# A change to a kernel

A Trainium2 kernel in raw Bass for eight cores. Each change is traced through the code before it is run; then its result is given, and at the end why.

## The inputs

From the reference program:

~~~python
D_MODEL = 1024
BATCH = 1
SEQ = 512
DEPTH = 1
MEM_LEN = 256
EPS = 1e-6
M_HEADS = 4
M_INNER = 2 * D_MODEL
M_HD = M_INNER // M_HEADS
M_CONV = 4
M_CHUNK = 128
A_HEADS = 8
A_QK = D_MODEL // 16
A_V = 2 * A_QK
A_WIDTH = A_HEADS * A_V
Q_BLOCK = 128
X_HEADS = 4
X_HD = D_MODEL // X_HEADS
X_WIDTH = X_HEADS * X_HD
REL_BUCKETS = 32
REL_MAX_DIST = 128
D_FF = 2816
N_BRANCH = 3
IN_SIZES = [M_INNER, M_INNER, M_HEADS, M_HEADS,
            A_HEADS * 2 * A_QK, A_HEADS * 2 * A_QK, A_WIDTH,
            X_WIDTH, N_BRANCH * D_MODEL]
IN_WIDTH = sum(IN_SIZES)
IN_SPLITS = [int(s) for s in np.cumsum(IN_SIZES)[:-1]]
kernel_name = 'hybrid_mlstm_diffattn_xattn_block'
~~~

The reference program's inputs, by name, type and shape, before any split over the cores:

~~~text
x: float32 [1, 512, 1024]
mem: float32 [1, 256, 1024]
positions: int32 [512]
rel_bias: float32 [32, 8]
ffn1_norm: float32 [1, 1024]
ffn1_w_gu: float32 [1, 1024, 5632]
ffn1_w_down: float32 [1, 2816, 1024]
mix_norm: float32 [1, 1024]
mem_norm: float32 [1, 1024]
w_in: float32 [1, 1024, 11272]
b_if: float32 [1, 8]
b_gate: float32 [1, 3072]
m_conv_w: float32 [1, 4, 2048]
m_conv_b: float32 [1, 2048]
m_wq: float32 [1, 4, 512, 512]
m_wk: float32 [1, 4, 512, 512]
m_wv: float32 [1, 4, 512, 512]
m_head_norm: float32 [1, 2048]
a_lam_q1: float32 [1, 64]
a_lam_k1: float32 [1, 64]
a_lam_q2: float32 [1, 64]
a_lam_k2: float32 [1, 64]
a_head_norm: float32 [1, 1024]
w_mem_kv: float32 [1, 1024, 2048]
w_branch_m: float32 [1, 2048, 1024]
w_branch_a: float32 [1, 1024, 1024]
w_branch_x: float32 [1, 1024, 1024]
w_out: float32 [1, 1024, 1024]
ffn2_norm: float32 [1, 1024]
ffn2_w_gu: float32 [1, 1024, 5632]
ffn2_w_down: float32 [1, 2816, 1024]
final_norm: float32 [1024]
~~~

## The kernel

This version passes the check below. Parts that the changes do not touch are left out, as marked.

~~~python
from contextlib import ExitStack
import numpy as np
import concourse.bass as bass
from concourse import mybir
F32 = mybir.dt.float32
F32R = mybir.dt.float32r
BF16 = mybir.dt.bfloat16
I32 = mybir.dt.int32
ALU = mybir.AluOpType
ACT = mybir.ActivationFunctionType
AX = mybir.AxisListType
CORES = 8
P = 128
S = 512
Q = S // CORES
OWN = slice(S - Q, S)
D = 1024
KD = D // P
# ... lines 19 to 21 left out
COLS = 256
# ... lines 23 to 26 left out
M_HEADS = 4
M_INNER = 2 * D
M_HD = M_INNER // M_HEADS
MK = M_HD // P
XM = M_HEADS * MK
# ... lines 32 to 34 left out
X_HD = D // X_HEADS
# ... lines 36 to 38 left out
A_SCALE = A_QK ** -0.5
X_SCALE = X_HD ** -0.5
HIDE = -1e30
KEYS4 = S // 4
QSTEP = 16
BSTEPS = Q // QSTEP
HALF = D // 2
C_XM, C_O, C_IF = 0, M_INNER, 2 * M_INNER
C_QA = C_IF + 2 * M_HEADS
C_KA, C_VA, C_QX, C_G = C_QA + D, C_QA + 2 * D, C_QA + 3 * D, C_QA + 4 * D
F_ROW = 32
GU = F // COLS
PARTS = ((0, 4), (4, 8), (8, GU))
LAST = len(PARTS) - 1
MEM_UNITS = (5, 6, 8, 9)
# ... lines 54 to 60 stand in the diff
    if h + 1 < M_HEADS:
        return ("xm", 2 * (h + 1)), ("xm", 2 * (h + 1) + 1)
    return (("ka", 0), ("ka", 1)) if h + 1 == M_HEADS else (("ka", 2), ("ka", 3))
def next_fill(h):
    return fill_blocks(h + 1)[0] if h + 1 < M_HEADS else ("ka", 2)
def fill_shape(name):
    return name, f"w_{name[0]}", name[1], KD, COLS, True
def side_blocks(h):
    if h == QA_HEAD:
        return [(("qa", c), "w_qa", c, 2, D, False) for c in range(4)]
    return [(("g", GATE[h], c), "w_g", 4 * GATE[h] + c, 2, D, False) for c in range(4)]
def weight_blocks():
    order = []
    def split(name, tensor, index, kts=KD, cols=COLS):
# ... lines 75 to 80 stand in the diff
            split(("up1", i), "gu1", GU + i)
            if i + 1 < GU:
                split(("gate1", i + 1), "gu1", i + 1)
        for c in range(4):
            split(("down1", p, c), f"down1_{p}", c, 2 * (hi - lo))
    split(("if", 0), "w_if", 0, KD, P)
    order.append(fill_shape(("xm", 0)))
    for c in range(4):
        plain(("qx", c), "w_qx", c, 2, D)
    order.append(fill_shape(("xm", 1)))
    for h in range(X_HEADS):
        plain(("xk", h), "w_xk", h, 2, D)
    for h in range(M_HEADS):
        if h:
            plain(("wv", h - 1), "wv", h - 1, MK, M_HD)
        f0, f1 = fill_blocks(h)
        order.append(fill_shape(f0))
# ... lines 98 to 123 stand in the diff
    for i in range(GU + 2):
        if i < GU:
            for kh in range(2):
                plain(("gu2", i, kh), "gu2", 2 * i + kh, 4, 2 * COLS)
        if i >= 2:
            plain(("down2", i - 2), "down2", i - 2, 2, D)
    return order
BLOCKS = weight_blocks()
NUMBER = {b[0]: n for n, b in enumerate(BLOCKS)}
SPLIT = [n for n, b in enumerate(BLOCKS) if b[5]]
SPLIT_NO = {n: i for i, n in enumerate(SPLIT)}
HALVED = [b[0] for b in BLOCKS if b[0][0] in ("down1", "xm", "ka")]
HALF_NO = {name: i for i, name in enumerate(HALVED)}
def hi_slots():
    held = [-1] * HI_SLOTS
    out = []
    for i, n in enumerate(SPLIT):
        later = i - SPLIT_NO[NUMBER[("if", 0)]] - 1
        slot = (later % HI_SLOTS) if later < 0 else later % HI_LATER
        out.append((slot, held[slot]))
        held[slot] = n
    return out
# ... lines 146 to 152 stand in the diff
    held = [-1 if gate is None else NUMBER[gate] for _, gate in SLOTS]
    loads = [0] * len(SLOTS)
    out = []
    for n in range(len(BLOCKS)):
        slot = min((s for s in range(len(SLOTS)) if held[s] < n), key=lambda s: held[s])
        loads[slot] += 1 if n else 0
        out.append((slot, loads[slot], held[slot]))
        held[slot] = n
    return out
RING = ring()
TURNS = ["qx"] + [f"x{_h}" for _h in range(X_HEADS)]
for _h in range(M_HEADS):
    TURNS += [f"q{_h}"] + ([f"y{_h - 1}"] if _h else []) + [f"k{_h}"] + ([] if _h else ["yx"]) + (["qa"] if _h == QA_HEAD else []) + [f"p{_h}"]
TURNS += [f"y{M_HEADS - 1}"]
TURN = {n: i for i, n in enumerate(TURNS)}
ROWS = [n for n in TURNS if n[0] != "y" or n == "yx"]
ROW = {n: i for i, n in enumerate(ROWS)}
# ... lines 170 to 181 left out
def build_in(nc, t, ctx):
# ... lines 183 to 185 left out
    def at(name, kb, shape, dtype=F32):
        return nc.alloc_sbuf_tensor_at(name, shape, dtype, offset=base + int(kb * KB))
# ... lines 188 to 204 left out
    smalls = at("smalls", 116.5, [P, 64])
# ... lines 206 to 226 left out
    xo = at("xo", 200, [P, HALF])
    h_own = at("h_own", 202, [P, KD, Q])
    mem_tok = at("mem_tok", 120, [P, MT, D])
# ... lines 230 to 233 left out
    g_sig = at("g_sig", 0, [P, 3, HALF])
    ym = at("ym", 6, [P, XM, Q])
    q_x = at("q_x", 10, [P, KD, Q])
    yx = at("yx", 12, [P, KD, Q])
# ... lines 238 to 255 left out
    tok = [at(f"tok{i}", 96 + 2 * i, [P, HALF]) for i in range(2)]
    q_f = at("q_f", 100, [P, MK, Q])
    qk_f = at("qk_f", 101, [P, MK, Q])
    s_w = at("s_w", 102, [P, NT, Q])
    s_row = at("s_row", 110.5, [P, COLS])
    pv_f = at("pv_f", 103, [P, MK, Q])
    qa_bd = at("qa_bd", 104, [P, A_HEADS, P])
    o_f = at("o_f", 108, [P, COLS])
    y_t = at("y_t", 109, [P, COLS])
    junk = at("junk", 110, [P, COLS], BF16)
    ka = [at(f"ka{i}", 48 + 2 * i, [P, S]) for i in range(A_HEADS)]
    x_tok = at("x_tok", 64, [P, NT, D])
    bias_sb = [at(f"bias_sb{i}", 80 + 2 * i, [P, S]) for i in range(4)]
# ... lines 269 to 279 stand in the diff
    act2 = [at(f"act2_{i}", 110.5 + 0.5 * i, [P, P]) for i in range(2)]
    fin_gain = at("fin_gain", 14, [P, HALF])
    y_out = at("y_out", 0, [P, HALF])
    w_raw = [at(f"w_raw{i}", kb, [P, 2048]) for i, (kb, _) in enumerate(SLOTS)]
    w_lo = [at(f"w_lo{i}", kb, [P, 2048], F32R) for i, (kb, _) in enumerate(SLOTS)]
    w_hi = [at(f"w_hi{i}", 176 + 8 * i, [P, 2048], F32R) for i in range(HI_SLOTS)]
    ident = cst[:, C_IDENT:C_IDENT + P]
    ident_r = at("ident_r", 207, [P, P], F32R)
    fold = cst[:, C_FOLD:C_FOLD + P]
    stack = cst[:, C_FOLD:C_FOLD + Q]
    mask = cst[:, C_MASK:C_MASK + Q]
    bias_dram = nc.dram_tensor("bias_dram", [A_HEADS * 4, Q, KEYS4], F32, kind="Internal").ap()
    pair = [ctx.enter_context(nc.psum_tensor(f"pair{i}", [P, 2, S], F32)) for i in range(4)]
    def bank(b):
        return pair[b // 2][:, b % 2, :]
# ... lines 295 to 305 left out
    hi_made, lo_made, block_done, half_done = sem("hi_made"), sem("lo_made"), sem("block_done"), sem("half_done")
# ... lines 307 to 330 left out
    tok_made, y_tok_made, tok_turned, fm_made = sem("tok_made"), sem("y_tok_made"), sem("tok_turned"), sem("fm_made")
    xm_made, tap_made, conv_made, silu_made = sem("xm_made"), sem("tap_made"), sem("conv_made"), sem("silu_made")
    o_made, bg_loaded, g_added, g_sig_made = sem("o_made"), sem("bg_loaded"), sem("g_added"), sem("g_sig_made")
# ... lines 334 to 344 left out
    bm_used, bx_used = sem("bm_used"), sem("bx_used")
# ... lines 346 to 352 left out
    def done(engine, name):
        engine.wait_ge(block_done, NUMBER[name] + 1)
    def tile_done(engine, name, j):
        if j == 0:
            engine.wait_ge(half_done, HALF_NO[name] + 1)
        else:
            done(engine, name)
    @block.sync
    def _(sp):
# ... lines 362 to 368 left out
        for n, (name, tensor, index, kts, cols, _) in enumerate(BLOCKS):
# ... lines 370 to 374 left out
            sp.dma_start(w_raw[slot][:, 0:kts * cols].rearrange("p (k c) -> p k c", c=cols), t[tensor][index])\
# ... lines 376 to 378 left out
        for half in range(2):
# ... lines 380 to 383 left out
    def _(pool):
# ... lines 385 to 401 left out
        for half in range(2):
            pool.dma_start(g_sig[half_rows(half), :, :].rearrange("q b c -> q (b c)"),
                           t["b_gate"][half:half + 1, :].to_broadcast([Q, 3 * HALF])).then_inc(bg_loaded, 16)
        done(pool, ("xv", 3))
# ... lines 406 to 415 left out
        for half in range(2):
            pool.dma_start(fin_gain[half_rows(half), :], t["fin_gain"][half:half + 1, :].to_broadcast([Q, HALF]))\
# ... lines 418 to 421 left out
    def _(act):
        a = nc.scalar
        chain = [0]
        def link(ins):
            chain[0] += 1
            ins.then_inc(chain_a, 1)
            act.wait_ge(chain_a, chain[0])
        def hi(n):
# ... lines 430 to 438 left out
        def ahead(name):
            hi(SPLIT[SPLIT_NO[NUMBER[name]] + AHEAD])
        def hi_of(name):
            hi(NUMBER[name])
        def ln_table():
            link(a.activation(smalls[:, 49:50], eps_c[:, 0:1], ACT.Ln))
        def rsqrt_mean(count, out, ln, src, n):
            ln_table()
            act.wait_ge(norm_summed, count)
            link(a.activation(ln, src, ACT.Ln, bias=eps_c[:, 0:1], scale=1.0 / n))
            a.activation(out, ln, ACT.Exp, scale=-0.5).then_inc(root_made, 1)
        act.wait_ge(consts_made, 3)
        a.activation(smalls[:, 48:49], eps_c[:, 0:1], ACT.Square)
        act.wait_ge(gains_loaded, 16)
        def x_hi(k):
# ... lines 454 to 456 left out
            a.activation(h_hl[:, 0, k, :], xT[:, k, :], ACT.Copy, scale=pcol("ffn1_norm", k)).then_inc(x_hi_made, 1)
# ... lines 458 to 466 left out
        hi(1)
        for g in range(4):
            a.activation(sq[:, 2 * g:2 * g + 2, :], xT[:, 2 * g:2 * g + 2, :], ACT.Square).then_inc(sq_made, 1)
        rsqrt_mean(ROOT["ffn1"], rinv[:, :], lnv[:, :], bank(4), D)
# ... lines 471 to 475 left out
        def mem_rows(n):
            act.wait_ge(mem_turned, n + 1)
            a.activation(mem_tok[:, n // 2, n % 2 * HALF:(n % 2 + 1) * HALF], bank(6), ACT.Copy).then_inc(mem_tok_made, 1)
# ... lines 479 to 483 left out
        for p, (lo, hi_) in enumerate(PARTS):
            for i in range(lo, hi_):
# ... lines 486 to 491 left out
                a.activation(act_hl[:, 0, 2 * (i - lo):2 * (i - lo) + 2, :], act_f[:, :, :], ACT.Copy)\
                    .then_inc(act_hi_made, 1)
                if i == 1:
                    act.wait_ge(mem_loaded, 16)
                    a.activation(mem_sq[:, :, :], mem_f[:, :, :], ACT.Square).then_inc(mem_sq_made, 1)
                if i == 2:
                    rsqrt_mean(ROOT["mem"], mem_rinv, lnv[:, 0:MEM], bank(5)[:, 0:MEM], D)
                if i in MEM_UNITS:
                    mem_rows(MEM_UNITS.index(i))
# ... lines 501 to 504 left out
            for m in range(KD):
                if m % 2 == 0:
                    ahead(("down1", p, m // 2))
                if p == LAST:
                    act.wait_ge(x_added, p * KD + m + 1)
                    a.activation(h_hl[:, 0, m, :], xT[:, m, :], ACT.Copy, scale=pcol("mix_norm", m)).then_inc(h_hi_made, 1)
                    if m >= 3:
                        act.wait_ge(mix_sq_added, m - 2)
                    a.activation(sqb[m % 2][:, :] if m else sq_sum[:, :], xT[:, m, :], ACT.Square)\
                        .then_inc(mix_sq_made, 1)
        act.wait_ge(bias_stored, 64 * BSTEPS)
        rsqrt_mean(ROOT["mix"], mix_rinv[:, :], lnv[:, :], bank(2), D)
        act.wait_ge(xo_turned, 1)
        a.activation(xo[:, :], bank(6), ACT.Copy).then_inc(xo_made, 1)
        def rows(name, src):
            i = ROW[name]
            if i >= 2:
                act.wait_ge(tok_turned, TURN[ROWS[i - 2]] + 1)
            a.activation(tok[i % 2][:, 0:src.shape[1]], src, ACT.Copy).then_inc(tok_made, 1)
        def tap3(x):
            h, e = divmod(x, MK)
            act.wait_ge(xm_made, x + 1)
            a.activation(xc[h % 2][:, e, :], xm_f[h % 2][:, e, 3:3 + S], ACT.Identity, bias=pcol("m_conv_b", x),
                         scale=pcol("m_conv_w", 16 * 3 + x)).then_inc(tap_made, 1)
# ... lines 529 to 543 left out
        link(a.activation(g_a[:, :], g_a[:, :], ACT.Exp, scale=-1.0))
# ... lines 545 to 547 left out
        done(act, ("qx", 3))
# ... lines 549 to 554 left out
        for h in range(2):
            done(act, ("xk", h))
# ... lines 557 to 559 left out
        for h in range(2, X_HEADS):
            done(act, ("xk", h))
# ... lines 562 to 565 left out
        silu(3)
        def x_exps():
            act.wait_ge(x_max, 1)
            for p in range(2):
                ins = a.activation(p_x[:, p, :], bank(3)[:, p * MEM:(p + 1) * MEM], ACT.Exp,
                                   bias=smalls[:, 18 + p:19 + p], scale=X_SCALE, accum_out=smalls[:, 20 + p:21 + p])
            ins.then_inc(x_exp, 1)
        def x_turns():
            act.wait_ge(x_turned, 1)
            a.activation(x_T[:, :, :, :].rearrange("p a b c -> p (a b c)"), bank(3), ACT.Copy).then_inc(x_T_made, 1)
        def pm_copy(n):
            act.wait_ge(pm_summed, n + 1)
            a.activation(pm[n // 2][:, n % 2 * 2:n % 2 * 2 + 2, :],
                         bank(2 + n % 2).rearrange("p (k c) -> p k c", k=2), ACT.Copy).then_inc(pm_made, 1)
# ... lines 580 to 586 stand in the diff
            link(a.activation(smalls[:, 41:42], bank(7)[:, 386:387], ACT.Ln, bias=eps_c[:, 0:1], scale=1.0 / M_HD))
            a.activation(smalls[:, 42:43], smalls[:, 41:42], ACT.Exp, scale=-0.5).then_inc(rms_made, 1)
        for h in range(M_HEADS):
            f0, f1 = fill_blocks(h)
            more = h + 1 < M_HEADS
            x0 = MK * (h + 1)
            def after_tile(f, j):
                if more:
                    tap3(x0 + 2 * f + j)
            if h:
                act.wait_ge(pv_ready, h)
                rows(f"p{h - 1}", bank(6)[:, COLS:])
            after_tile(0, 0)
            if h:
# ... lines 601 to 608 left out
            done(act, ("wq", h))
# ... lines 610 to 612 left out
            done(act, ("o", h, 1))
            if h:
                act.wait_ge(y_tok_made, h)
            a.activation(o_f[:, :], bank(4)[:, 0:COLS], ACT.Sigmoid).then_inc(o_made, 1)
            if h == 0:
                x_turns()
                for n in range(4):
                    pm_copy(n)
            token_major(h, 0)
            done(act, ("wk", h))
            rows(f"k{h}", bank(5)[:, 0:COLS])
            token_major(h, 1)
            if h == 0:
                done(act, ("xv", 3))
                rows("yx", bank(3))
            hi_of(f1)
            token_major(h, 2)
            if h == QA_HEAD:
# ... lines 631 to 637 stand in the diff
            token_major(h, 3)
            act.wait_ge(scored, h + 1)
            a.activation(s_row[:, :], bank(6)[:, 0:COLS], ACT.Copy).then_inc(s_row_made, 1)
            if more:
                silu(x0 + 2)
            after_tile(1, 1)
            if more:
                silu(x0 + 3)
        def exps(e):
            act.wait_ge(a_shifted, e + 1)
            a.activation(probs[e % 2][:, :], probs[e % 2][:, :], ACT.Exp, bias=smalls[:, 8 + e % 2:9 + e % 2],
                         scale=A_SCALE, accum_out=smalls[:, 10 + e % 2:11 + e % 2]).then_inc(a_exp, 1)
        def x_tok_copy(i):
            act.wait_ge(xt2_summed, i + 1)
            st, c = divmod(i, 2)
            a.activation(x_tok[:, st, c * HALF:(c + 1) * HALF], bank(2 - i % 2 * 2), ACT.Copy,
                         scale=r_tok[:, st:st + 1]).then_inc(xt2_made, 1)
# ... lines 655 to 659 left out
        def a_rms(half):
            done(act, ("va", 2 * half + 1))
            sq2, ln2 = smalls[:, 24 + 2 * half:26 + 2 * half], smalls[:, 56 + 2 * half:58 + 2 * half]
            for j in range(2):
                ins = a.activation(junk[:, j * P:(j + 1) * P], bank(4 + half)[:, j * P:(j + 1) * P], ACT.Square,
# ... lines 665 to 667 left out
            link(a.activation(ln2, sq2, ACT.Ln, bias=eps_c[:, 0:1], scale=1.0 / P))
            a.activation(smalls[:, 28 + 2 * half:30 + 2 * half], ln2, ACT.Exp, scale=-0.5).then_inc(a_r_made, 1)
# ... lines 670 to 693 left out
        def mg_copy(n):
            act.wait_ge(mg_turned, n + 1)
            a.activation(mg[:, 4 * n:4 * n + 4, :], turned(6 + n), ACT.Copy).then_inc(mg_made, 1)
        def rms(first, out):
            for n in range(2):
                act.wait_ge(x2_made, first + n + 1)
                a.activation(m_t[:, quarter(n)], xo[:, quarter(n)], ACT.Square,
# ... lines 701 to 703 left out
            link(a.activation(smalls[:, 45:46], bank(7)[:, 386:387], ACT.Ln, bias=eps_c[:, 0:1], scale=1.0 / D))
            a.activation(out, smalls[:, 45:46], ACT.Exp, scale=-0.5).then_inc(root_made, 1)
# ... lines 706 to 712 left out
        for i in range(GU + 1):
            if i < GU:
                done(act, ("gu2", i, 1))
                if i >= 2:
                    act.wait_ge(act2_made, i - 1)
                a.activation(gs2[i % 2][:, :], bank(i % 2)[:, 0:P], ACT.Silu, scale=smalls[:, 46:47])\
# ... lines 719 to 723 left out
    def _(dve):
        v = nc.vector
        chain = [0]
        def link(ins):
            chain[0] += 1
            ins.then_inc(chain_d, 1)
            dve.wait_ge(chain_d, chain[0])
        def lo(n):
# ... lines 732 to 737 left out
        def ahead(name):
            lo(SPLIT[SPLIT_NO[NUMBER[name]] + AHEAD])
        def lo_of(name):
            lo(NUMBER[name])
        def cols_bc(cols, tiles):
            return cols.unsqueeze(2).to_broadcast([P, tiles, Q])
        def positions():
# ... lines 745 to 755 left out
            v.scalar_tensor_tensor(out=pos_r[:, :], in0=pos_hf[:, :], scalar=65536.0, in1=pos_lf[:, :], op0=ALU.mult,
                                   op1=ALU.add).then_inc(pos_made, 1)
# ... lines 758 to 797 left out
        def scale_gate(i):
            done(dve, ("gate1", i))
# ... lines 800 to 808 left out
        lo(1)
        for g in range(1, 4):
            dve.wait_ge(sq_made, g + 1)
            link(v.tensor_tensor(sq[:, 0:2, :], sq[:, 0:2, :], sq[:, 2 * g:2 * g + 2, :], ALU.add))
        v.tensor_tensor(sq[:, 0, :], sq[:, 0, :], sq[:, 1, :], ALU.add).then_inc(sq_added, 1)
# ... lines 814 to 817 left out
        def add_square(m):
# ... lines 819 to 821 left out
            v.tensor_tensor(sq_sum[:, :], sq_sum[:, :], sqb[m % 2][:, :], ALU.add).then_inc(mix_sq_added, 1)
        for p, (first, last) in enumerate(PARTS):
            for i in range(first, last):
# ... lines 825 to 831 left out
                done(dve, ("up1", i))
# ... lines 833 to 839 left out
                if i == 1:
                    dve.wait_ge(mem_sq_made, 1)
                    for n in (4, 2, 1):
                        ins = v.tensor_tensor(mem_sq[:, 0:n, :], mem_sq[:, 0:n, :], mem_sq[:, n:2 * n, :], ALU.add)
# ... lines 844 to 856 left out
            for m in range(KD):
# ... lines 858 to 860 left out
                v.scalar_tensor_tensor(out=xT[:, m, :], in0=bank(4 + m % 4), scalar=0.5, in1=xT[:, m, :],
                                       op0=ALU.mult, op1=ALU.add).then_inc(x_added, 1)
# ... lines 863 to 872 left out
        link(v.tensor_scalar(g_pen[:, :], valid[0:M_HEADS, :], -1.0, -HIDE, ALU.add, ALU.mult))
# ... lines 874 to 884 left out
        def taps(x):
            h, e = divmod(x, MK)
            dve.wait_ge(tap_made, x + 1)
            for tap in range(3):
                ins = v.scalar_tensor_tensor(out=xc[h % 2][:, e, :], in0=xm_f[h % 2][:, e, tap:tap + S],
                                             scalar=pcol("m_conv_w", 16 * tap + x), in1=xc[h % 2][:, e, :],
                                             op0=ALU.mult, op1=ALU.add)
# ... lines 892 to 894 left out
        def turned_copy(name, dst, b=7, tiles=MK):
            dve.wait_ge(tok_turned, TURN[name] + 1)
            v.tensor_copy(dst, turned(b, tiles)).then_inc(fm_made, 1)
        xm_copy(0)
        done(dve, ("if", 0))
# ... lines 900 to 904 left out
        link(v.scalar_tensor_tensor(out=g_a[:, :], in0=g_f[:, :], scalar=0.0, in1=g_a[:, :], op0=ALU.min,
                                    op1=ALU.subtract))
        link(v.tensor_tensor(g_a[:, :], g_a[:, :], g_val[:, :], ALU.mult))
        link(v.tensor_tensor_scan(g_b[:, :], one_row[:, :], g_a[:, :], 0.0, ALU.mult, ALU.add))
        link(v.tensor_tensor(g_i[:, :], g_i[:, :], g_b[:, :], ALU.subtract))
        link(v.tensor_tensor(g_i[:, :], g_i[:, :], g_pen[:, :], ALU.add))
# ... lines 911 to 931 left out
        for h in range(M_HEADS):
            for st in range(NT):
                src, c = bank(6)[:, h * Q:(h + 1) * Q], tokc[:, st, h:h + 1]
                if st < NT - 1:
                    ins = v.tensor_scalar(wT[:, h, st, :], src, c, None, ALU.add)
                else:
                    ins = v.scalar_tensor_tensor(out=wT[:, h, st, :], in0=src, scalar=c, in1=mask, op0=ALU.add,
                                                 op1=ALU.add)
        ins.then_inc(w_arg, 1)
        link(v.tensor_tensor(smalls[:, 6:7], smalls[:, 3:4], smalls[:, 2:3], ALU.subtract))
        link(v.tensor_scalar(lamc[Q:P, :], smalls[Q:P, 6:7], -LAM_INIT, None, ALU.add))
# ... lines 943 to 953 left out
        def yx_copy():
            dve.wait_ge(tok_turned, TURN["yx"] + 1)
            for p in range(2):
                ins = v.tensor_copy(yx[:, 4 * p:4 * p + 4, :].rearrange("p (a j) q -> p j a q", a=2),
                                    bank(7)[:, p * MEM:(p + 1) * MEM].rearrange("p (j a q) -> p j a q", j=2, a=2))
            ins.then_inc(fm_made, 1)
        def pv_copy(h):
            dve.wait_ge(pv_ready, h + 1)
            den, d = bank(7)[:, 384:385], smalls[:, 38:39]
            link(v.scalar_tensor_tensor(out=d, in0=den, scalar=-1.0, in1=em_c[:, h:h + 1], op0=ALU.mult, op1=ALU.max))
            link(v.tensor_tensor(d, den, d, ALU.max))
            v.reciprocal(smalls[:, 36:37], d).then_inc(den_made, 1)
            turned_copy(f"p{h}", pv_f[:, :, :])
        def y_tok(h):
            dve.wait_ge(o_made, h + 1)
# ... lines 969 to 975 stand in the diff
            v.tensor_tensor(ym[:, MK * h:MK * (h + 1), :], turned(7), cols_bc(pcol("m_head_norm", MK * h, MK), MK),
                            ALU.mult).then_inc(fm_made, 1)
        def qa_copy():
            dve.wait_ge(zeros_made, 1)
            dve.wait_ge(tok_turned, TURN["qa"] + 1)
            for half in range(2):
                r = half_rows(half)
                ins = v.tensor_copy(qa_bd[r, :, r], turned(7, A_HEADS)[r])
            ins.then_inc(fm_made, 1)
        def ka_copy(e):
            tile_done(dve, ("ka", e // 2), e % 2)
            v.tensor_tensor(ka[e][:, :], bank(e % 2), mix_rinv[:, :], ALU.mult).then_inc(ka_made, 1)
        for h in range(M_HEADS):
# ... lines 989 to 1016 left out
            if h != QA_HEAD:
                if h == 0:
                    dve.wait_ge(bg_loaded, 32)
                b = GATE[h]
                done(dve, ("g", b, 3))
                v.tensor_tensor(g_sig[:, b, :], bank(4), g_sig[:, b, :], ALU.add).then_inc(g_added, 1)
# ... lines 1023 to 1027 left out
                taps(x0 + 2)
            else:
                ka_copy(2)
            dve.wait_ge(s_turned, h + 1)
            if h == 0:
                dve.wait_ge(w_made, 1)
            for half in range(2):
                st = slice(2 * half, 2 * half + 2)
                keys = bank(6)[:, COLS:].rearrange("p (j a q) -> p a j q", a=2, q=Q)[:, half]
                ins = v.scalar_tensor_tensor(out=s_w[:, st, :], in0=keys, scalar=M_SCALE, in1=wT[:, h, st, :],
                                             op0=ALU.mult, op1=ALU.mult)
            ins.then_inc(sw_made, 1)
            if more:
                xm_copy(x0 + 3)
# ... lines 1042 to 1047 stand in the diff
            if e >= 2:
                dve.wait_ge(a_turned, e - 1)
            top = smalls[:, 12 + e % 2:13 + e % 2]
            link(v.tensor_tensor_reduce(probs[e % 2][:, :], bank(4 + e % 2), bias_sb[e % 4][:, :], 1.0, HIDE * 10,
                                        ALU.add, ALU.max, top))
            v.tensor_scalar(smalls[:, 8 + e % 2:9 + e % 2], top, -A_SCALE, None, ALU.mult).then_inc(a_shifted, 1)
        def mix(e):
            dve.wait_ge(a_exp, e + 1)
            r = smalls[:, 14 + e % 2:15 + e % 2]
            link(v.reciprocal(r, smalls[:, 10 + e % 2:11 + e % 2]))
            link(v.tensor_tensor(r, r, lamc[:, :], ALU.mult))
            v.tensor_scalar(probs[e % 2][:, :], probs[e % 2][:, :], r, None, ALU.mult).then_inc(a_mixed, 1)
        def a_sum(e):
            dve.wait_ge(a_turned, e + 1)
            two = bank(6 + e % 2).rearrange("p (k a q) -> p k a q", a=2, q=Q)
            v.tensor_reduce(a_T[e // 4][:, :, e % 4, :], two.rearrange("p k a q -> p k q a"), AX.X, ALU.add)\
                .then_inc(a_T_made, 1)
        def a_norm(half):
            dve.wait_ge(a_r_made, half + 1)
            rr = smalls[:, 28 + 2 * half:30 + 2 * half].unsqueeze(2).to_broadcast([P, 2, P])
            v.tensor_tensor(a_row[half][:, :].rearrange("p (j c) -> p j c", c=P),
                            bank(4 + half)[:, 0:COLS].rearrange("p (j c) -> p j c", c=P), rr, ALU.mult)\
                .then_inc(a_row_made, 1)
# ... lines 1071 to 1081 left out
        y_tok(M_HEADS - 1)
        mix(0)
        mix(1)
        ka_copy(6)
        y_m(M_HEADS - 1)
        ka_copy(7)
        for e in range(0, A_HEADS, 2):
            if e:
                mix(e)
                mix(e + 1)
            a_sum(e)
            a_sum(e + 1)
            if e + 2 < A_HEADS:
                shift(e + 2)
# ... lines 1096 to 1112 stand in the diff
            v.tensor_tensor(merged[:, c], merged[:, c], m_t[:, c], ALU.add).then_inc(merged_made, 1)
        done(dve, ("out", 3))
        for n in range(2):
            v.tensor_tensor(xo[:, quarter(n)], bank(4)[:, quarter(n)], xo[:, quarter(n)], ALU.add).then_inc(x2_made, 1)
        for n in range(2):
            tiles = slice(4 * n, 4 * n + 4)
            dve.wait_ge(n_turned, n + 1)
            v.tensor_tensor(n_f[:, tiles, :], turned(6 + n), cols_bc(pcol("ffn2_norm", 4 * n, 4), 4), ALU.mult)\
                .then_inc(n_ready, 1)
        dve.wait_ge(root_made, ROOT["ffn2"])
        for i in range(GU):
            dve.wait_ge(g2_silu, i + 1)
            if i >= 2:
                dve.wait_ge(act2_turned, i - 1)
            v.scalar_tensor_tensor(out=act2[i % 2][:, :], in0=bank(i % 2)[:, P:2 * P], scalar=smalls[:, 46:47],
                                   in1=gs2[i % 2][:, :], op0=ALU.mult, op1=ALU.mult).then_inc(act2_made, 1)
        done(dve, ("down2", GU - 1))
        dve.wait_ge(x2_made, 2)
        for n in range(2):
            c = quarter(n)
            v.scalar_tensor_tensor(out=xo[:, c], in0=bank(5)[:, c], scalar=0.5, in1=xo[:, c], op0=ALU.mult,
                                   op1=ALU.add).then_inc(x2_made, 1)
# ... lines 1135 to 1140 left out
    def _(pe):
# ... lines 1142 to 1153 left out
        def own(name, out, x, k0=0, first=True, last=True, heads=None):
            n = NUMBER[name]
            kts, cols = BLOCKS[n][3:5]
            slot, loads, _ = RING[n]
            pe.wait_ge(raw_loaded[slot], 16 * loads)
            w = w_raw[slot][:, 0:kts * cols].rearrange("p (k h c) -> p k h c", k=kts, h=2)
            for k in range(kts):
                for half in range(2):
                    tile = x(k0 + k) if heads is None else x[:, k, heads + half, :]
                    ins = mm(out[half_rows(half), :], tile, w[:, k, half, :], start=first and k == 0,
                             stop=last and k == kts - 1, tile_position=(0, half * Q))
            ins.then_inc(block_done, 1)
        def h_tile(k):
            return h_own[:, k, :]
        def turn(name):
            n = TURN[name]
            if name[0] == "y" and name != "yx":
                pe.wait_ge(y_tok_made, int(name[1]) + 1)
                src = y_t
            else:
                if name[0] == "p":
                    pe.wait_ge(den_made, int(name[1]) + 1)
                pe.wait_ge(tok_made, ROW[name] + 1)
                src = tok[ROW[name] % 2]
            if n:
                pe.wait_ge(fm_made, n)
            for j in range(4 if name in ("qx", "qa", "yx") or name[0] == "x" else 2):
# ... lines 1181 to 1255 left out
        for p, (lo, hi) in enumerate(PARTS):
            for i in range(lo, hi):
# ... lines 1258 to 1263 left out
                elif i < BSTEPS:
# ... lines 1265 to 1268 left out
                if i in MEM_UNITS:
                    mem_turn(MEM_UNITS.index(i))
# ... lines 1271 to 1274 left out
            def act_tile(k):
                pe.wait_ge(act_ready, lo + k // 2 + 1)
            for m in range(KD):
# ... lines 1278 to 1282 left out
                elif m == 2:
# ... lines 1284 to 1288 left out
                elif m > 1:
# ... lines 1290 to 1322 left out
        for c in range(4):
            own(("qx", c), bank(3), h_tile, 2 * c, c == 0, c == 3)
# ... lines 1325 to 1327 left out
        def xk_block(h):
            if h == 0:
                pe.wait_ge(fm_made, TURN["qx"] + 1)
            elif h == 1:
                pe.wait_ge(root_made, ROOT["mix"])
            else:
                pe.wait_ge(tok_made, ROW[f"x{h - 2}"] + 1)
            own(("xk", h), bank(3 - h % 2), lambda k: q_x[:, 2 * h + k, :])
# ... lines 1336 to 1357 left out
        def x_scores():
            pe.wait_ge(fm_made, TURN["x3"] + 1)
            pe.wait_ge(tok_made, ROW["x3"] + 1)
# ... lines 1361 to 1391 left out
            w = w_raw[slot][:, :].rearrange("p (k h c) -> p k h c", k=4, h=2)
            for k in range(4):
                for half in range(2):
                    e = 2 * p + half
                    ins = mm(bank(3)[half_rows(half), p * X_HD:(p + 1) * X_HD], pm[k0 // 4][:, k, e * Q:(e + 1) * Q],
                             w[:, k, half, :], start=k0 + k == 0, stop=k0 + k == KD - 1, tile_position=(0, half * Q))
            ins.then_inc(block_done, 1)
        def token_major(h, st):
            n = NT * h + st
            if n:
                pe.wait_ge(xt_made, n)
            for e in range(MK):
                ins = nc.tensor.transpose(bank(2)[:, e * P:(e + 1) * P],
# ... lines 1405 to 1417 stand in the diff
                    xm_tile(MK * (h + 1) + 2 * f + j, late)
                else:
                    ka_tile(2 * f + j, late)
            fill_tile(0, 0, lambda: turn(f"p{h - 1}" if h else "x2"))
            if h:
                head_num(h - 1)
            else:
                turn("x3")
            fill_tile(0, 1)
            if h:
                head_fold(h - 1)
            else:
                x_scores()
            pe.wait_ge(silu_made, MK * (h + 1))
            if h == 0:
                pe.wait_ge(w_arg, 1)
            own(("wq", h), bank(5)[:, 0:COLS], lambda k: xc[h % 2][:, k, OWN])
            if h and h - 1 != QA_HEAD:
                pe.wait_ge(g_sig_made, h)
            own(("o", h, 0), bank(4)[:, 0:COLS], h_tile, 0, True, False)
            if h == 0:
                x_turn()
            turn(f"q{h}")
            own(("o", h, 1), bank(4)[:, 0:COLS], h_tile, 4, False, True)
            if h == 0:
# ... lines 1443 to 1448 stand in the diff
            if h:
                turn(f"y{h - 1}")
            token_major(h, 1)
# ... lines 1452 to 1457 stand in the diff
                    turn(f"k{h}")
                    token_major(h, 2)
# ... lines 1460 to 1465 stand in the diff
            for k in range(MK):
                for half in range(2):
                    ins = mm(bank(6)[half_rows(half), 0:COLS], qk_f[:, k, :],
                             xc[h % 2][:, k, half * COLS:(half + 1) * COLS], start=k == 0, stop=k == MK - 1,
                             tile_position=(0, half * Q))
            ins.then_inc(scored, 1)
            def turn_scores():
                pe.wait_ge(s_row_made, h + 1)
                for j in range(2):
                    ins = nc.tensor.transpose(bank(6)[:, COLS + j * P:COLS + (j + 1) * P], s_row[:, j * P:(j + 1) * P],
# ... lines 1476 to 1481 stand in the diff
            for st in range(NT):
                x_rows = xm_tok[:, st, :].rearrange("p (j a c) -> p a j c", a=2, c=P)
                for half in range(2):
                    mm(pv[half_rows(half), :, :], s_w[:, st, :], x_rows[:, half], start=st == 0, stop=st == NT - 1,
                       tile_position=(0, half * Q))
            for st in range(NT):
                for half in range(2):
                    ins = mm(bank(7)[half_rows(half), 384:385], s_w[:, st, :], ones[:, 0:1], start=st == 0,
                             stop=st == NT - 1, tile_position=(0, half * Q))
            ins.then_inc(pv_ready, 1)
        def scores(e):
            pe.wait_ge(ka_made, e + 1)
            if e == 0:
                pe.wait_ge(fm_made, TURN["qa"] + 1)
                pe.wait_ge(g_sig_made, 3)
# ... lines 1497 to 1499 left out
        def turn_probs(e):
# ... lines 1501 to 1503 left out
            elif e == 1:
                pe.wait_ge(fm_made, TURN[f"y{M_HEADS - 1}"] + 1)
# ... lines 1506 to 1508 left out
        def turn_x(i):
            st, c = divmod(i, 2)
            if i >= 2:
                pe.wait_ge(xt2_made, i - 1)
            elif i == 1:
                pe.wait_ge(ka_made, 7)
            for j in range(4):
                for part in range(2):
                    ins = mm(bank(2 - i % 2 * 2)[:, j * P:(j + 1) * P],
                             h_hl[:, part, 4 * c + j, st * P:(st + 1) * P], ident_r[:, :], start=part == 0, stop=part == 1)
            ins.then_inc(xt2_summed, 1)
        def mix_x(n):
            half, p = divmod(n, 4)
            pe.wait_ge(a_T_made, 4 * half + 4)
            pe.wait_ge(ka_made, A_HEADS)
            pe.wait_ge(xt2_made, 8)
            if n >= 2:
                pe.wait_ge(xa_made, n - 1)
            for j in range(2):
                k = 2 * p + j
                for st in range(NT):
                    ins = mm(bank(1 - n % 2)[:, j * COLS:(j + 1) * COLS], x_tok[:, st, k * P:(k + 1) * P],
                             a_T[half][:, st, :, :].rearrange("p h q -> p (h q)"), start=st == 0, stop=st == NT - 1)
            ins.then_inc(xa_summed, 1)
        def va_block(half, j):
            pe.wait_ge(xa_made, 4 * half + 4)
            pe.wait_ge(a_shifted, 7 + half)
            own(("va", 2 * half + j), bank(4 + half)[:, j * P:(j + 1) * P], xa[half], heads=2 * j)
        def turn_heads(half):
            pe.wait_ge(a_row_made, half + 1)
            pe.wait_ge(a_T_made, A_HEADS)
# ... lines 1540 to 1553 stand in the diff
        head_fold(M_HEADS - 1)
        scores(0)
# ... lines 1556 to 1605 stand in the diff
        def turn_rows(b, src, n):
            for j in range(2):
                c = n * COLS + j * P
                ins = nc.tensor.transpose(bank(b)[:, j * P:(j + 1) * P], src[:, c:c + P], ident)
            return ins
        for n in range(2):
            pe.wait_ge(merged_made, n + 1)
            turn_rows(6 + n, merged, n).then_inc(mg_turned, 1)
        for c in range(4):
            if c % 2 == 0:
                pe.wait_ge(mg_made, c // 2 + 1)
            own(("out", c), bank(4), lambda k: mg[:, k, :], 2 * c, c == 0, c == 3)
        for n in range(2):
# ... lines 1619 to 1630 left out
        for i in range(GU + 2):
            if i < GU:
                if i >= 2:
                    pe.wait_ge(act2_made, i - 1)
                for kh in range(2):
                    if i == 0:
                        pe.wait_ge(n_ready, kh + 1)
                    own(("gu2", i, kh), bank(i % 2)[:, 0:2 * P], lambda k: n_f[:, k, :], 4 * kh, kh == 0, kh == 1)
# ... lines 1639 to 1642 left out
            if i >= 2:
                pe.wait_ge(act2_ready, i - 1)
                own(("down2", i - 2), bank(5), lambda k: act2_T[:, k, :], 2 * (i - 2), i == 2, i == GU + 1)
# ... lines 1646 to 1665 left out
def constants():
    slot, q = np.arange(P)[:, None], np.arange(Q)[None, :]
    eye, own = np.eye(P, dtype=np.float32), np.eye(Q, dtype=np.float32)
    hidden = np.where(slot <= P - Q + q, 0.0, HIDE).astype(np.float32)
    return np.concatenate([eye, np.tile(own, (2, 2)), hidden], axis=1)
def layer_arrays(a):
    w_in = a["w_in"]
    gates = np.zeros((D, P), np.float32)
    gates[:, 0:M_HEADS] = w_in[:, C_IF:C_IF + M_HEADS]
    gates[:, F_ROW:F_ROW + M_HEADS] = w_in[:, C_IF + M_HEADS:C_QA]
    gu2 = a["ffn2_w_gu"].reshape(D, 2, GU, 2, P).transpose(0, 2, 3, 1, 4).reshape(D, GU, 2 * COLS)
    w_o = w_in[:, C_O:C_IF].reshape(D, M_HEADS, M_HD)
    w_g = w_in[:, C_G:].reshape(D, 3, D)
    out = {
        "gu1": column_blocks(a["ffn1_w_gu"], COLS),
        "gu2": np.concatenate([own_blocks(gu2[:, i], 4) for i in range(GU)]),
        "w_xk": np.concatenate([own_blocks(halved(w.T), 2) for w in np.split(a["w_mem_kv"][:, 0:D], X_HEADS, axis=1)]),
        "w_xv": np.concatenate([own_blocks(w, 4) for w in np.split(a["w_mem_kv"][:, D:], 2, axis=1)]),
# ... lines 1684 to 1688 left out
        "w_va": np.concatenate([own_blocks(w, KD) for w in np.split(w_in[:, C_VA:C_QX], 4, axis=1)]),
        "w_qx": own_blocks(halved(w_in[:, C_QX:C_G]), 2),
        "wq": head_blocks(a["m_wq"]), "wk": head_blocks(a["m_wk"].transpose(0, 2, 1)), "wv": head_blocks(a["m_wv"]),
        "w_bm": own_blocks(halved(a["w_branch_m"]), 2), "w_ba": own_blocks(halved(a["w_branch_a"]), 2),
# ... lines 1693 to 1697 left out
    for p, (lo, hi) in enumerate(PARTS):
        out[f"down1_{p}"] = column_blocks(a["ffn1_w_down"][lo * COLS:hi * COLS], COLS)
    out["par"] = np.concatenate([a[name].reshape(-1, P).T for name in PAR], axis=1)
    out["cst"] = constants()
    out["b_gate"] = halved(a["b_gate"].reshape(3, D)).reshape(3, 2, HALF).transpose(1, 0, 2).reshape(2, 3 * HALF)
    out["fin_gain"] = halved(a["final_norm"].reshape(1, D)).reshape(2, HALF)
# ... lines 1704 to 1706 left out
    before = np.concatenate([rb[0:1], rb[:-1]])
# ... lines 1708 to 1716 left out
def kernel(**inputs):
# ... lines 1718 to 1729 left out
    t["out"] = nc.dram_tensor("out", (Q, D), F32, kind="ExternalOutput").ap()
    build(nc, t)
    r = _run(nc, [{f"in_{n}": x for n, x in m.items()} for m in maps], core_ids=list(range(CORES)))
    rows = [r.results[core]["out"] for core in range(CORES)]
    return np.concatenate(rows).reshape(1, S, D)
~~~

## The check

Each version is built for the chip and then run in the instruction-level simulator with its race detector on. The run must end, and the outputs must be finite and agree with the reference within bounds. A version can fail by a data race, a semaphore race, a deadlock, NaN or inf, wrong values, a read of memory that it has not written, or a refusal by the build. The simulator fills memory that was never written with NaN and refuses most reads of bytes that still belong to an earlier tile.

## Change 1, to the kernel above

~~~diff
--- before.py
+++ after.py
@@ -54,7 +54,11 @@
 X_PARTS = ((0, 1), (1, 2), (2, 4), (4, 6), (6, 8))
 AHEAD = 2
 QA_HEAD = 2
-GATE = {0: 0, 1: 1, 3: 2}
+GATE = {0: 2, 1: 0, 3: 1}
+BRANCH = {1: [("bx", c) for c in range(4)], 2: [("bm", 0), None, ("bm", 1)], 3: [("bm", m) for m in range(2, 6)]}
+def branch_at(h, place):
+    names = BRANCH.get(h, [])
+    return names[place] if place < len(names) else None
 HI_SLOTS, HI_LATER = 3, 2
 ROOT = {name: i + 1 for i, name in enumerate(("ffn1", "mem", "mix", "ffn2", "final"))}
 def fill_blocks(h):
@@ -75,6 +79,10 @@
         order.append((name, tensor, index, kts, cols, True))
     def plain(name, tensor, index, kts, cols):
         order.append((name, tensor, index, kts, cols, False))
+    def branch(h, place):
+        name = branch_at(h, place)
+        if name:
+            plain(name, f"w_{name[0]}", name[1], 2, D)
     split(("gate1", 0), "gu1", 0)
     for p, (lo, hi) in enumerate(PARTS):
         for i in range(lo, hi):
@@ -98,26 +106,23 @@
         plain(("wq", h), "wq", h, MK, M_HD)
         for c in range(2):
             plain(("o", h, c), "w_o", 2 * h + c, 4, M_HD)
+        branch(h, 0)
         plain(("wk", h), "wk", h, MK, M_HD)
+        branch(h, 1)
         if h == 0:
             for c in range(4):
                 plain(("xv", c), "w_xv", c, 4, 2 * X_HD)
         order.extend(side_blocks(h))
+        branch(h, 2)
         order.append(fill_shape(f1))
+        branch(h, 3)
     plain(("wv", M_HEADS - 1), "wv", M_HEADS - 1, MK, M_HD)
     for name in fill_blocks(M_HEADS):
         order.append(fill_shape(name))
-    def values(half):
-        for c in (2 * half, 2 * half + 1):
-            plain(("va", c), "w_va", c, KD, COLS)
-    def branch(name, lo, hi):
-        for c in range(lo, hi):
-            plain((name, c), f"w_{name}", c, 2, D)
-    branch("bm", 0, 5)
-    values(0)
-    branch("bm", 5, 8)
-    values(1)
-    branch("bx", 0, 4)
+    for half in range(2):
+        plain(("va", 2 * half), "w_va", 2 * half, KD, COLS)
+        plain(("va", 2 * half + 1), "w_va", 2 * half + 1, KD, COLS)
+        plain(("bm", 6 + half), "w_bm", 6 + half, 2, D)
     for name in ("ba", "out"):
         for c in range(4):
             plain((name, c), f"w_{name}", c, 2, D)
@@ -146,7 +151,7 @@
 HI = hi_slots()
 SLOTS = ([(144 + 8 * i, None) for i in range(4)] + [(136, ("up1", 3)), (192, ("if", 0))]
          + [(128, ("wq", 0)), (120, ("wk", 0))] + [(176 + 8 * i, ("ka", 3)) for i in range(2)]
-         + [(16 + 8 * i, ("bm", 1)) for i in range(4)]
+         + [(16 + 8 * i, ("va", 0)) for i in range(4)]
          + [(80, ("va", 0)), (88, ("va", 0)), (48, ("va", 1)), (64, ("va", 2)), (72, ("va", 2)), (96, ("va", 2)),
             (56, ("va", 3))])
 def ring():
@@ -269,11 +274,11 @@
     probs = [at(f"probs{i}", 88 + 2 * i, [P, S]) for i in range(2)]
     a_T = [at(f"a_T{i}", 92 + 4 * i, [P, NT, 4, Q]) for i in range(2)]
     xa = [at(f"xa{i}", 48 + 8 * i, [P, KD, 4, Q]) for i in range(2)]
-    a_row = [at(f"a_row{i}", 10 + i, [P, COLS]) for i in range(2)]
+    a_row = [at(f"a_row{i}", 12 + i, [P, COLS]) for i in range(2)]
     ya = at("ya", 108, [P, A_HEADS, Q])
-    merged = at("merged", 6, [P, HALF])
+    merged = at("merged", 10, [P, HALF])
     m_t = at("m_t", 8, [P, HALF])
-    mg = at("mg", 10, [P, KD, Q])
+    mg = at("mg", 6, [P, KD, Q])
     n_f = at("n_f", 12, [P, KD, Q])
     act2_T = at("act2_T", 104, [P, KF, Q])
     gs2 = [at(f"gs2_{i}", 109.5 + 0.5 * i, [P, P]) for i in range(2)]
@@ -580,7 +585,7 @@
         def head_sq(h):
             done(act, ("wv", h))
             act.wait_ge(den_made, h + 1)
-            a.activation(junk[:, :], bank(3)[:, 0:COLS], ACT.Square, scale=smalls[:, 36:37],
+            a.activation(junk[:, :], bank(6)[:, 0:COLS], ACT.Square, scale=smalls[:, 36:37],
                          accum_out=smalls[:, 40:41]).then_inc(y_sq_made, 1)
         def head_rms(h):
             act.wait_ge(y_folded, h + 1)
@@ -631,7 +636,7 @@
                 done(act, ("qa", 3))
                 rows("qa", bank(4))
             else:
-                act.wait_ge(g_added, GATE[h] + 1)
+                act.wait_ge(g_added, list(GATE).index(h) + 1)
                 a.activation(g_sig[:, GATE[h], :], g_sig[:, GATE[h], :], ACT.Sigmoid).then_inc(g_sig_made, 1)
             hi_of(next_fill(h))
             after_tile(1, 0)
@@ -969,7 +974,7 @@
             dve.wait_ge(rms_made, h + 1)
             rr = smalls[:, 37:38]
             link(v.tensor_tensor(rr, smalls[:, 36:37], smalls[:, 42:43], ALU.mult))
-            v.scalar_tensor_tensor(out=y_t[:, :], in0=bank(3)[:, 0:COLS], scalar=rr, in1=o_f[:, :], op0=ALU.mult,
+            v.scalar_tensor_tensor(out=y_t[:, :], in0=bank(6)[:, 0:COLS], scalar=rr, in1=o_f[:, :], op0=ALU.mult,
                                    op1=ALU.mult).then_inc(y_tok_made, 1)
         def y_m(h):
             dve.wait_ge(tok_turned, TURN[f"y{h}"] + 1)
@@ -1042,6 +1047,10 @@
                 taps(x0 + 3)
             else:
                 ka_copy(3)
+            if h == 1:
+                dve.wait_ge(g_sig_made, 1)
+                done(dve, ("bx", 3))
+                v.tensor_tensor(merged[:, :], bank(3), g_sig[:, 2, :], ALU.mult).then_inc(bx_used, 1)
         def shift(e):
             dve.wait_ge(a_scored, e + 1)
             dve.wait_ge(bias_loaded[e % 4], 32 * (e // 4 + 1))
@@ -1096,17 +1105,15 @@
                 shift(e + 3)
         a_norm(0)
         ya_copy(0)
+        a_norm(1)
         dve.wait_ge(g_sig_made, 3)
         done(dve, ("bm", 7))
-        v.tensor_tensor(merged[:, :], bank(3), g_sig[:, 0, :], ALU.mult).then_inc(bm_used, 1)
-        a_norm(1)
+        link(v.tensor_tensor(m_t[:, :], bank(3), g_sig[:, 0, :], ALU.mult))
+        dve.wait_ge(bx_used, 1)
+        v.tensor_tensor(merged[:, :], merged[:, :], m_t[:, :], ALU.add).then_inc(bm_used, 1)
         ya_copy(1)
-        done(dve, ("bx", 3))
-        link(v.tensor_tensor(m_t[:, :], bank(2), g_sig[:, 2, :], ALU.mult))
+        done(dve, ("ba", 3))
         dve.wait_ge(bm_used, 1)
-        v.tensor_tensor(merged[:, :], merged[:, :], m_t[:, :], ALU.add).then_inc(bx_used, 1)
-        done(dve, ("ba", 3))
-        dve.wait_ge(bx_used, 1)
         for n in range(2):
             c = quarter(n)
             link(v.tensor_tensor(m_t[:, c], bank(1)[:, c], g_sig[:, 1, c], ALU.mult))
@@ -1405,13 +1412,26 @@
                                           xm_f[h % 2][:, e, 3 + st * P:3 + (st + 1) * P], ident)
             ins.then_inc(xt_turned, 1)
         def head_num(h):
-            if h == 0:
-                pe.wait_ge(tok_made, ROW["yx"] + 1)
             pe.wait_ge(fm_made, TURN[f"p{h}"] + 1)
-            own(("wv", h), bank(3)[:, 0:COLS], lambda k: pv_f[:, k, :])
+            own(("wv", h), bank(6)[:, 0:COLS], lambda k: pv_f[:, k, :])
         def head_fold(h):
             pe.wait_ge(y_sq_made, h + 1)
             mm(bank(7)[:, 386:387], fold, smalls[:, 40:41], start=True, stop=True).then_inc(y_folded, 1)
+        def branch(h, place):
+            name = branch_at(h, place)
+            if name and name[0] == "bx":
+                c = name[1]
+                if c == 0:
+                    pe.wait_ge(fm_made, TURN["yx"] + 1)
+                own(name, bank(3), lambda k: yx[:, k, :], 2 * c, c == 0, c == 3)
+            elif name:
+                bm_block(name[1])
+        def bm_block(m):
+            if m == 0:
+                pe.wait_ge(bx_used, 1)
+            if m % 2 == 0:
+                pe.wait_ge(fm_made, TURN[f"y{m // 2}"] + 1)
+            own(("bm", m), bank(3), lambda k: ym[:, k, :], 2 * m, m == 0, m == 7)
         for h in range(M_HEADS):
             def fill_tile(f, j, late=None):
                 if h + 1 < M_HEADS:
@@ -1443,6 +1463,7 @@
                 for n in range(4):
                     pm_sum(n)
                 pe.wait_ge(pm_made, 3)
+            branch(h, 0)
             token_major(h, 0)
             pe.wait_ge(fm_made, TURN[f"q{h}"] + 1)
             own(("wk", h), bank(5)[:, 0:COLS], lambda k: q_f[:, k, :])
@@ -1452,6 +1473,7 @@
             if h == 0:
                 for c in range(4):
                     xv_block(c)
+            branch(h, 1)
             pe.wait_ge(o_made, h + 1)
             for c, b in enumerate(side_blocks(h)):
                 if c == 2:
@@ -1460,6 +1482,7 @@
                 if c == 3 and h == 0:
                     turn("yx")
                 own(b[0], bank(4), h_tile, 2 * c, c == 0, c == 3)
+            branch(h, 2)
             fill_tile(1, 0, (lambda: turn("qa")) if h == QA_HEAD else None)
             token_major(h, 3)
             pe.wait_ge(fm_made, TURN[f"k{h}"] + 1)
@@ -1476,6 +1499,7 @@
                                               ident)
                 ins.then_inc(s_turned, 1)
             fill_tile(1, 1, turn_scores)
+            branch(h, 3)
             pe.wait_ge(sw_made, h + 1)
             pe.wait_ge(xt_made, NT * (h + 1))
             pv = bank(6)[:, COLS:].rearrange("p (j c) -> p j c", c=P)
@@ -1540,14 +1564,6 @@
             for j in range(2):
                 ins = nc.tensor.transpose(bank(6 + half)[:, j * P:(j + 1) * P], a_row[half][:, j * P:(j + 1) * P], ident)
             ins.then_inc(ya_turned, 1)
-        def bm_block(m):
-            if m == 0:
-                pe.wait_ge(y_tok_made, M_HEADS)
-            elif m == 6:
-                pe.wait_ge(fm_made, TURN[f"y{M_HEADS - 1}"] + 1)
-            own(("bm", m), bank(3), lambda k: ym[:, k, :], 2 * m, m == 0, m == 7)
-        def bx_block(c):
-            own(("bx", c), bank(2), lambda k: yx[:, k, :], 2 * c, c == 0, c == 3)
         ka_tile(4, lambda: turn(f"p{M_HEADS - 1}"))
         head_num(M_HEADS - 1)
         ka_tile(5)
@@ -1556,50 +1572,42 @@
         scores(1)
         ka_tile(6)
         turn(f"y{M_HEADS - 1}")
+        turn_x(0)
         ka_tile(7)
         turn_probs(0)
         turn_probs(1)
         scores(2)
         scores(3)
-        for i in range(4):
+        for i in range(1, 8):
             turn_x(i)
-        bm_block(0)
         turn_probs(2)
         turn_probs(3)
         scores(4)
         scores(5)
-        for i in range(4, 8):
-            turn_x(i)
-        bm_block(1)
         mix_x(0)
+        mix_x(1)
         turn_probs(4)
         turn_probs(5)
         scores(6)
         scores(7)
-        mix_x(1)
-        bm_block(2)
         mix_x(2)
-        bm_block(3)
+        mix_x(3)
         turn_probs(6)
         turn_probs(7)
-        mix_x(3)
-        bm_block(4)
         mix_x(4)
         va_block(0, 0)
         va_block(0, 1)
         mix_x(5)
-        bm_block(5)
         mix_x(6)
+        mix_x(7)
+        turn_heads(0)
         bm_block(6)
-        turn_heads(0)
-        mix_x(7)
-        bm_block(7)
         va_block(1, 0)
         va_block(1, 1)
+        bm_block(7)
         for c in range(4):
-            bx_block(c)
-        turn_heads(1)
-        for c in range(4):
+            if c == 2:
+                turn_heads(1)
             if c % 2 == 0:
                 pe.wait_ge(ya_made, c // 2 + 1)
             own(("ba", c), bank(1), lambda k: ya[:, k, :], 2 * c, c == 0, c == 3)
~~~

### Trace

1. Hunks in order.
 - `GATE` is permuted; `BRANCH`/`branch_at` are added.
 - `weight_blocks` puts bx into head 1, bm0-1 into head 2 and bm2-5 into head 3. The tail becomes va0, va1, bm6, va2, va3, bm7.
 - The gate of the slots at 16-48 KiB goes from `("bm", 1)` to `("va", 0)`.
 - `a_row` moves to 12-14, `merged` to 10-12, `mg` to 6-8.
 - `head_sq` and `y_tok` read bank 6.
 - The `g_added` wait goes by list index.
 - DVE writes `merged` at h == 1; its tail order changes.
 - PE `head_num` writes bank 6; `branch` calls are added and `bm_block` moves; bx goes from bank 2 to bank 3.
 - PE's tail is reordered: turn_x(0) before ka_tile(7), turn_x 1..7 together, mix_x pairs, and turn_heads(1) inside ba.

2. Does PE's order match BLOCKS? `done` counts blocks, so a mismatch would be fatal. Head 1 list: wv0, f0, wq, o0, o1, bx0, wk, bx1, g×4, bx2, f1, bx3. PE: fill_tile(0,0), head_num(0), fill_tile(0,1), wq, o0, o1, branch 0, wk, branch 1, side, branch 2, fill f1, branch 3. Equal. Head 0 has no branch, so xv against branch 1 does not matter. Head 2 gives bm0 at place 0, None, bm1 at place 2, and place 3 is out of range. Head 3 gives bm2..bm5. Tail on PE: va0, va1, bm6, va2, va3, bm7, ba. Equal.

3. Can the ring deadlock? About eight slots are live in the heads (four, 136, 192, 128, 120). `f1` of head 3 has before it bm4, g3..g0, bm3, wk, bm2, so its load waits for bm2. ACT reaches `hi_of(f1)` after `done(act, ("wk", h))`, past bm2. For `next_fill(1)` the eight before are wv1, bx3, f1, bx2, g3..g0. The load waits for g0, and ACT has already waited for g_added, which follows g3. For ka3 they are ka2, wv3, bm5, ka1, bm4, g3, g2, g1, all ahead of it on PE. The split order is unchanged, so the `hi_slots` order is too. The DVE `lo` calls in the heads are left out.

4. Is the slot gate late enough? The 16-48 slots are freed by va0. turn_x still reads `h_hl`, and va_block(0,0) follows turn_x(7) and mix_x(4). By the Trainium skill's TensorE page, matmuls complete in program order, so those reads are over. Slot 88-96 holds probs and a_T0: turn_probs(7) and mix_x(3) precede va0. Slots 64-80 and 96-104 are gated by va2; mix_x(7) now stands before bm6, still ahead of va2. Good.

5. Bank 6, columns 0:COLS. head_num(h) waits `fm_made, TURN[f"p{h}"] + 1`. That turn used tok, which ACT had copied from bank 6, so ACT's read is finished; s_row was copied before turn_scores. DVE's read of the keys precedes sw_made, which pv waited for. Its start=True clears bits over the bank, but the pv group is closed. ACT squares after `done(act, ("wv", h))`, and DVE reads after rms_made, which follows that square.
 The next PE writer is the score product of head h+1. Before it `turn(f"y{h - 1}")` waits y_tok_made. In the tail turn("y3") waits y_tok_made 4 ahead of turn_probs(0). The matmuls between go to banks 5, 4, 7, 2, with ka in 0/1. No collision on printed lines.

6. Bank 3. The old wait for tok_made of yx is gone; does bx0 overwrite data ACT still copies? bx0 waits `fm_made, TURN["yx"] + 1`; the yx turn waited for tok_made, which is the end of ACT's read of bank 3. The group stays open through head 1 while token_major uses bank 2 and the side blocks bank 4. DVE reads after `done(dve, ("bx", 3))` and increments bx_used; bm0 waits bx_used 1. From bm0 to bm7 turn_x uses banks 2 and 0, mix_x 1 and 0, scores and va 4 and 5, turned probs 6 and 7. No start touches bank 3 in between.

7. Are the ym values ready? bm_block waits on y(m//2) at even m. bm0: y0, turned in head 1. bm2: y1, turned in head 2. bm4: y2, turned in head 3 before token_major(3,1), and bm4 is at place 2 after it. bm6: y3. Odd m reuse the wait of the preceding block.

8. Gates. Head 0 now makes g_sig block 2, then head 1 block 0, head 3 block 1. Waits `list(GATE).index(h) + 1` are 1, 2, 3, matching the increments. merged in head 1 reads block 2 and waits g_sig_made 1, the right block. ACT's write of block 0 in head 1 is in other bytes.

9. SBUF. merged 10-12 overlies q_x, last read by xk before head 0; bx3 is later on PE. yx is 12-14, untouched until a_norm(0), which follows va1. ym is 6-10; m_t 8-10 is written after `done(dve, ("bm", 7))`. mg 6-8 is written after mg_turned, behind all bm reads, and no longer overlies merged at 10-12. n_f 12-14 follows a_row's transposes. Left-out buffers at 10-12 cannot be checked.

10. DVE tail: m_t is linked, `bx_used` is waited, merged is added with bm_used, then bm_used is waited before m_t is rewritten. Same-engine hazards all have waits. Does ya_copy(1) behind bm7 block PE? PE issues bm7, ba0 and ba1 (ya_made 1, given by ya_copy(0)), then turn_heads(1), which waits a_row_made 2. a_norm(1) stands before the bm7 wait, so it arrives. ba2 waits ya_made 2, after turn_heads(1). No cycle. ba0 in bank 1: va_block(1) waited xa_made 8, so bank 1 is read out.

11. turn_x regrouped. turn_x(0) in bank 2 follows pv's wait of xt_made 16. turn_x(1) waits ka_made 7, freeing bank 0. turn_x(7) waits xt2_made 6, and stands before scores(4). If ACT ran exps(4) before x_tok_copy(5), the two would block each other. The ACT tail (670 to 693) is left out and unchanged. With exps(2) and exps(3) between copies there is no cycle: scores(2) and scores(3) and turn_probs(0), (1) are issued earlier, so shift(2), shift(3) can run.

12. mix_x pairs: mix_x(1) needs only a_T_made 4 and bank 0 after xt2_made 8. mix_x(3), now before turn_probs(6), waits xa_made 2; ACT could at most be behind exps(7), whose scores are already issued. mix_x(4) waits a_T_made 8 after turn_probs(7).

13. Forecast: a pass. The riskiest new access is head_num in bank 6, closed by turn's `pe.wait_ge(y_tok_made, int(name[1]) + 1)` before the next score product. The remaining risk is a deadlock through the unseen ACT order of x_tok copies, then an unseen buffer at 10-12.

Verdict before the run: it passes the check (chance of passing: 80 in 100).

### Result

The version passed the check.

## Why change 1 passed

A near version failed with a data race:

~~~text
PsumBankConflict: PSUM bank conflict (core 0): Activation READ(pair2) and the earlier PE WRITE(pair2) both use PSUM bank 5, partitions 0-31, and nothing orders them: the earlier instruction is PE instruction #3112 and engine Activation is only synchronized with PE instructions through #3109.
Prior Instruction I-5758 :  PE Matmult out=[dt.float32@pair2_set+640:[[1024, 64], [1, 128]]] in=[dt.float32@w_raw5_169_set+256:[[2048, 128], [1, 128]], dt.float32@xa1_149_set+384:[[2048, 128], [1, 64]]] start_tensor_calc=False stop_tensor_calc=False tile_size=(128, 64) tile_position=(0, 0) 
[cut]
~~~

From that version to this one:

~~~diff
--- before.py
+++ after.py
@@ -120,11 +120,8 @@
     for name in fill_blocks(M_HEADS):
         order.append(fill_shape(name))
-    def values(half):
-        for c in (2 * half, 2 * half + 1):
-            plain(("va", c), "w_va", c, KD, COLS)
-    values(0)
-    values(1)
-    for m in (6, 7):
-        plain(("bm", m), "w_bm", m, 2, D)
+    for half in range(2):
+        plain(("va", 2 * half), "w_va", 2 * half, KD, COLS)
+        plain(("va", 2 * half + 1), "w_va", 2 * half + 1, KD, COLS)
+        plain(("bm", 6 + half), "w_bm", 6 + half, 2, D)
     for name in ("ba", "out"):
         for c in range(4):
~~~

The easiest break is a PE order that differs from the list order. The helper `done` makes a consumer count blocks: `engine.wait_ge(block_done, NUMBER[name] + 1)`. `own` increments `block_done` once per block, whatever its name. The wait is right only if the named block is among the first `NUMBER[name] + 1` blocks that PE issues, as it is when PE issues blocks in `BLOCKS` order. In the passing version the tail loop lists va0, va1, bm6, va2, va3, bm7, which is exactly PE's order.

The near version listed va0, va1, va2, va3, bm6, bm7. If va0 has number n, va3 was n+3, so `done(act, ("va", 2 * half + 1))` for half 1 waited for n+4. PE's tail was as printed, since the near diff changes only the list, so the n blocks before va0 together with va0, va1, bm6 and va2 already supply n+4. ACT's Square over `bank(4 + half)` could then start while va3 was still writing.

The message fits. Its PE write is at pair2 element 640, which is bank 5 column 128, the `j` = 1 half, with `xa1` as input. ACT was synchronized only through PE #3109, while the write is #3112. The reading instruction is cut, so `a_rms(1)` is likely. Listing `("bm", 6 + half)` after each pair of va blocks makes the wait include va3.

The trace in hindsight. The forecast was right. Step 2 decided it: it named a count mismatch as fatal and compared both tails, va0, va1, bm6, va2, va3, bm7.

Step 5 is false in "The matmuls between go to banks 5, 4, 7, 2, with ka in 0/1": from head 1 on, `branch(h, 0)` also writes bank 3 there, and in heads 1 and 2 the tiles filled there are xm tiles, not ka. No printed write in between goes to bank 6, so its conclusion stands.

Step 9 is false in saying that `mg` "no longer overlies merged". Before the change `merged` was at 6-8 and `mg` at 10-12, so the two never overlapped; they swapped places and are still apart.

Step 3's eight-block distances recount correctly. Steps 3, 9 and 11 left open the DVE `lo` calls, unseen buffers at 10-12 and ACT's copy order. The pass settles these for the simulator; on a chip they are not run.

To carry over. When blocks are moved in a kernel whose waits count completions by list position, compare the producer's issue order with the list block by block, up to the last consumer. A block that finishes earlier than listed releases the wait for another block too soon.
